# A change to a kernel

A Trainium2 kernel in Tile. Each change is traced through the code before it is run; then its result is given, and at the end why.

## The inputs

From the reference program:

~~~python
D_MODEL = 2048
BATCH = 1
SEQ = 256
DEPTH = 2
A_HEAD_DIM = 128
A_WIDTH = D_MODEL // 2
A_HEADS = A_WIDTH // A_HEAD_DIM
DILATED_BRANCHES = ((128, 1), (512, 4), (2048, 16))
BAND_BLOCK = 128
B_CHANNELS = D_MODEL - A_WIDTH
CONV_WIDTH = 31
C_HEADS = 4
C_V_WIDTH = D_MODEL
C_V_DIM = C_V_WIDTH // C_HEADS
C_QK_DIM = C_V_DIM // 2
C_QK_WIDTH = C_HEADS * C_QK_DIM
C_CHUNK = 64
FFN_HIDDEN = 4 * D_MODEL
DEEPNORM_ALPHA = (2 * DEPTH) ** 0.25
DEEPNORM_BETA = (8 * DEPTH) ** -0.25
LN_EPS = 1e-5
N_EVEN = (DEPTH + 1) // 2
N_ODD = DEPTH // 2
EVEN_IN_WIDTH = 3 * A_WIDTH + 2 * B_CHANNELS
ODD_IN_WIDTH = 2 * C_QK_WIDTH + 2 * C_V_WIDTH + 2 * C_HEADS
kernel_name = "dilated_conv_mlstm_deepnorm_hybrid"
_drawn_inputs = setup_inputs
def setup_inputs(seed: int = 0) -> dict:
    key = jax.random.key(seed)
    ks = iter(jax.random.split(key, 32))
    def nrm(shape, scale):
        return scale * jax.random.normal(next(ks), shape, jnp.float32)
    D = D_MODEL
    x = nrm((BATCH, SEQ, D), 1.0)
    even_col = jnp.ones((EVEN_IN_WIDTH,), jnp.float32).at[2 * A_WIDTH:3 * A_WIDTH].set(DEEPNORM_BETA)
    even_w_in = nrm((N_EVEN, D, EVEN_IN_WIDTH), D ** -0.5) * even_col
    even_conv_w = nrm((N_EVEN, CONV_WIDTH, B_CHANNELS), CONV_WIDTH ** -0.5)
    even_conv_b = nrm((N_EVEN, B_CHANNELS), 0.02)
    even_conv_ln_g = 1.0 + nrm((N_EVEN, B_CHANNELS), 0.05)
    even_conv_ln_b = nrm((N_EVEN, B_CHANNELS), 0.02)
    even_w_out = nrm((N_EVEN, D, D), D ** -0.5 * DEEPNORM_BETA)
    odd_col = jnp.ones((ODD_IN_WIDTH,), jnp.float32).at[2 * C_QK_WIDTH:2 * C_QK_WIDTH + C_V_WIDTH].set(DEEPNORM_BETA)
    odd_w_in = nrm((N_ODD, D, ODD_IN_WIDTH), D ** -0.5) * odd_col
    odd_igate_b = nrm((N_ODD, C_HEADS), 0.1)
    odd_fgate_b = jnp.linspace(3.0, 6.0, C_HEADS, dtype=jnp.float32)[None, :] + nrm((N_ODD, C_HEADS), 0.1)
    odd_norm_g = 1.0 + nrm((N_ODD, C_V_WIDTH), 0.05)
    odd_w_out = nrm((N_ODD, C_V_WIDTH, D), C_V_WIDTH ** -0.5 * DEEPNORM_BETA)
    mix_ln_g = 1.0 + nrm((DEPTH, D), 0.05)
    mix_ln_b = nrm((DEPTH, D), 0.02)
    ffn_w1 = nrm((DEPTH, D, FFN_HIDDEN), D ** -0.5 * DEEPNORM_BETA)
    ffn_w2 = nrm((DEPTH, FFN_HIDDEN, D), FFN_HIDDEN ** -0.5 * DEEPNORM_BETA)
    ffn_ln_g = 1.0 + nrm((DEPTH, D), 0.05)
    ffn_ln_b = nrm((DEPTH, D), 0.02)
    return {"x": x, "even_w_in": even_w_in, "even_conv_w": even_conv_w, "even_conv_b": even_conv_b,
            "even_conv_ln_g": even_conv_ln_g, "even_conv_ln_b": even_conv_ln_b, "even_w_out": even_w_out,
            "odd_w_in": odd_w_in, "odd_igate_b": odd_igate_b, "odd_fgate_b": odd_fgate_b,
            "odd_norm_g": odd_norm_g, "odd_w_out": odd_w_out, "mix_ln_g": mix_ln_g, "mix_ln_b": mix_ln_b,
            "ffn_w1": ffn_w1, "ffn_w2": ffn_w2, "ffn_ln_g": ffn_ln_g, "ffn_ln_b": ffn_ln_b}
def setup_inputs(seed=0):
    import zlib
    import numpy as np
    out = dict(_drawn_inputs(seed))
    spreads = {}
    factors = {'even_conv_b': 8.0,
     'even_conv_ln_g': 6.087,
     'even_conv_ln_b': 8.0,
     'odd_igate_b': 64.0,
     'odd_norm_g': 6.064}
    for name, (base, spread) in spreads.items():
        noise = np.random.default_rng([zlib.crc32(name.encode()), seed]).standard_normal(out[name].shape)
        drawn = base * np.exp(spread * noise) if base else spread * noise
        out[name] = __import__('jax').numpy.asarray(drawn.astype(out[name].dtype))
    for name, factor in factors.items():
        out[name] = (out[name] * factor).astype(out[name].dtype)
    return out
~~~

## The kernel

This version passes the check below.

~~~python
import math
from contextlib import ExitStack
import numpy as np
import concourse.bass as bass
import concourse.tile as tile
from concourse import mybir
from concourse._compat import with_exitstack
FT = mybir.dt.float32
FR = mybir.dt.float32r
I32 = mybir.dt.int32
AF = mybir.ActivationFunctionType
OP = mybir.AluOpType
D = 2048
T = 256
KT = D // 128
DEPTH = 2
ALPHA = float((2 * DEPTH) ** 0.25)
EPS = 1e-5
HID = 4 * D
TAPS = 31
NH = 8
EQ = float(128 ** -0.5)
NBUF = 8
XBUF = 4
RAWBUF = 4
SKEW = 6
HOLD = 4
MAGIC = float(0x5F3759DF - 0x00400000)
TAP_RATE = 1.72
GATE_AT = [64 * (k // 4) + 8 * (k % 4) for k in range(KT)]
GW = 64 * 3 + 24 + 128
class Group:
    def __init__(self, name, w, base, act, pairs):
        self.name, self.w, self.base, self.act, self.pairs = name, w, base, act, pairs
def stage_order(items, head, tail):
    n, d, order = len(items), SKEW, []
    lo = 0
    if head:
        lo = 8
        order += [(t, 0) for t in items[:d]]
        for i in range(lo - d):
            order += [(items[i], 1), (items[d + i], 0)]
        order += [(t, 1) for t in items[lo - d:lo]]
    hi = n - d if tail else n
    order += [(t, tb) for t in items[lo:hi] for tb in (0, 1)]
    return order + [(t, tb) for tb in (0, 1) for t in items[hi:]]
@with_exitstack
def trunk_kernel(ctx, tc, a, out):
    nc = tc.nc
    V, A, PE, SY = nc.vector, nc.scalar, nc.tensor, nc.sync
    const = ctx.enter_context(tc.tile_pool(name="const", bufs=1, side="left"))
    acts = ctx.enter_context(tc.tile_pool(name="acts", bufs=1, side="left"))
    wraw = ctx.enter_context(tc.tile_pool(name="wraw", bufs=RAWBUF, side="left"))
    wsplit = ctx.enter_context(tc.tile_pool(name="wsplit", bufs=NBUF, side="left"))
    stat = ctx.enter_context(tc.tile_pool(name="stat", bufs=4, side="left"))
    psum = ctx.enter_context(tc.tile_pool(name="psum", bufs=2, space=bass.MemoryType.PSUM))
    ctx.enter_context(tc.manual_schedule())
    act = {}
    for n in "AB":
        act[n] = (acts.tile([128, KT, T], FR, name=f"act{n}h"), acts.tile([128, KT, T], FR, name=f"act{n}l"))
    ident = const.tile([128, 128], FT, name="ident")
    ones = const.tile([128, 128], FT, name="ones")
    eps = const.tile([128, 2], FT, name="eps")
    groups = []
    for i, n in enumerate(("u0", "u1", "u2", "u3", "v0", "k0", "q0", "k1", "q1", "v1")):
        groups.append(Group("E" + n, "we_in", i * 8, "A", [(2 * j, 2 * j + 1) for j in range(8)]))
    for half in range(2):
        for n in range(4):
            groups.append(Group(f"EO{half}{n}", "we_out", (half * 4 + n) * 4, "B",
                                [(8 * half + 2 * j, 8 * half + 2 * j + 1) for j in range(4)]))
    full = [(2 * j, 2 * j + 1) for j in range(8)]
    def ffn(layer):
        for c in range(4):
            for n in range(4):
                groups.append(Group(f"F{layer}u{c}{n}", f"w1_{layer}", (c * 4 + n) * 8, "A", full))
            for n in range(4):
                groups.append(Group(f"F{layer}d{c}{n}", f"w2_{layer}", (c * 4 + n) * 8, "B", full))
    ffn(0)
    for i, n in enumerate(("k0", "q0", "v0", "v1", "o0", "o1", "k1", "q1", "v2", "v3", "o2", "o3")):
        groups.append(Group("D" + n, "wo_in", i * 8, "A", full))
    for n in range(4):
        groups.append(Group(f"DO{n}", "wo_out", n * 8, "B", full))
    ffn(1)
    tiles, stages = [], {}
    for g in groups:
        for i in range(len(g.pairs)):
            key = {"E": 0, "F0": 1, "D": 2, "F1": 3}[g.name[:1] if g.name[0] != "F" else g.name[:2]]
            stages.setdefault(key, []).append((g, len(tiles), i))
            tiles.append((g.w, g.base + i))
    steps = []
    for key in range(4):
        steps += stage_order(stages[key], key > 0, True)
    units = []
    last, first_use, start, end, when, seen = {}, {}, {}, {}, {}, {}
    for u, ((g, j, i), tb) in enumerate(steps):
        k = seen.get((g.name, tb), 0)
        seen[g.name, tb] = k + 1
        units.append((g, j, g.pairs[i], tb, k == 0, k == len(g.pairs) - 1))
        start.setdefault(g.name, u)
        first_use.setdefault(j, u)
        last[j] = when[g.name, i, tb] = end[g.name, tb] = u
    hold = set()
    tasks = {}
    def at(u, f, *args):
        tasks.setdefault(u, []).append((f, args))
    raws, hl = {}, {}
    state = {"raw": 0, "split": 0}
    extra = {"pool": None}
    slots = {"base": [], "extra": []}
    def load_one():
        j = state["raw"]
        if j < len(tiles):
            w, i = tiles[j]
            raws[j] = wraw.tile([128, 1024], FT, name="raw")
            if j == 0:
                for c in (slice(0, 512), slice(512, 1024)):
                    SY.dma_start(raws[j][:, c], a[w][i][:, c])
            else:
                SY.dma_start(raws[j], a[w][i])
            state["raw"] += 1
    def split_one(u):
        j = state["split"]
        if j == len(tiles) or (u in hold and first_use[j] > u + HOLD):
            return
        for k, pool, n in (("extra", extra["pool"], XBUF), ("base", wsplit, NBUF)):
            if pool is None:
                continue
            while slots[k] and last[slots[k][0]] < u:
                slots[k].pop(0)
            if len(slots[k]) < n:
                slots[k].append(j)
                break
        else:
            return
        r = raws.pop(j)
        h = pool.tile([128, 1024], FR, name="wh")
        l = pool.tile([128, 1024], FR, name="wl")
        for c in (slice(0, 512), slice(512, 1024)) if j == 0 else (slice(0, 1024),):
            A.activation(h[:, c], r[:, c], AF.Copy)
            V.tensor_tensor(l[:, c], r[:, c], h.bitcast(FT)[:, c], op=OP.subtract)
        hl[j] = (h, l)
        state["split"] += 1
        load_one()
    def open_extra():
        extra["s"] = ExitStack()
        extra["pool"] = extra["s"].enter_context(tc.tile_pool(name="wsplit2", bufs=XBUF, side="right"))
    def stop_extra():
        extra["pool"] = None
    def close_extra():
        extra["s"].close()
        slots["extra"].clear()
    def to_act(name, kt, tp, cols, src=None):
        h, l = act[name]
        A.activation(h[:, kt, cols], tp, AF.Copy)
        V.tensor_tensor(l[:, kt, cols], tp, h.bitcast(FT)[:, kt, cols], op=OP.subtract)
    def transpose4(src, width=4):
        tp = psum.tile([128, 512], FT, name="tp")
        for i in range(width):
            PE.transpose(tp[:, i * 128:(i + 1) * 128], src[:, i * 128:(i + 1) * 128], ident)
        return tp
    def rsqrt(v, n, pool, shape, tag):
        nh = pool.tile(shape, FT, name=tag + "nh")
        yi = pool.tile(shape, I32, name=tag + "yi")
        y = pool.tile(shape, FT, name=tag + "y")
        t = pool.tile(shape, FT, name=tag + "t")
        V.tensor_scalar(nh, v, EPS, -0.5, op0=OP.add, op1=OP.mult)
        V.tensor_scalar(yi, nh.bitcast(I32), 0x7FFFFFFF, 1, op0=OP.bitwise_and, op1=OP.logical_shift_right)
        V.tensor_scalar(y.bitcast(I32), yi, -1.0, MAGIC, op0=OP.mult, op1=OP.add)
        for _ in range(3):
            if n == 1:
                V.scalar_tensor_tensor(t, y, nh, y, op0=OP.mult, op1=OP.mult)
            else:
                V.tensor_tensor(t, y, y, op=OP.mult)
                V.tensor_tensor(t, t, nh, op=OP.mult)
            V.scalar_tensor_tensor(y, t, 1.5, y, op0=OP.add, op1=OP.mult)
        return y
    xh, xl = act["A"]
    def load_x(i):
        r = wraw.tile([128, 1024], FT, name="raw")
        for c in (slice(0, 512), slice(512, 1024)) if i == 0 else (slice(0, 1024),):
            SY.dma_start(r[:, c], a["xt"][i][:, c])
        return r
    def split_x(i, r):
        n = 2 if i == 0 else 4
        for k in range(0, 4, n):
            s = slice(4 * i + k, 4 * i + k + n)
            r3 = r[:, k * T:(k + n) * T].rearrange("p (k t) -> p k t", t=T)
            A.activation(xh[:, s, :], r3, AF.Copy)
            V.tensor_tensor(xl[:, s, :], r3, xh.bitcast(FT)[:, s, :], op=OP.subtract)
    r = load_x(0)
    load_one()
    split_x(0, r)
    for i in range(1, 4):
        r = load_x(i)
        split_one(0)
        load_one()
        split_x(i, r)
        split_one(0)
    while state["raw"] < state["split"] + RAWBUF:
        load_one()
    SY.dma_start(ident, a["ident"])
    V.memset(ones, 1.0 / 1024.0)
    V.memset(eps, EPS)
    def warm(f):
        A.activation(eps[:, 1:2], eps[:, 0:1], f)
    cstack = ctx.enter_context(ExitStack())
    conv_p = cstack.enter_context(tc.tile_pool(name="convp", bufs=1, side="left"))
    astack = ExitStack()
    att_p = astack.enter_context(tc.tile_pool(name="attp", bufs=1, side="right"))
    box = {}
    PAD = TAPS - 1
    hT = conv_p.tile([128, 8, PAD + T], FT, name="hT")
    cv = conv_p.tile([128, 8, T], FT, name="cv")
    cpar = conv_p.tile([128, 8, TAPS + 3], FT, name="cpar")
    def even_consts():
        SY.dma_start(cpar, a["cpar"])
        V.memset(hT[:, :, 0:PAD], 0.0)
    at(0, even_consts)
    def glu(acc, i, tb):
        sg = conv_p.tile([128, 256], FT, name="c1", bufs=4)
        gl = conv_p.tile([128, 256], FT, name="c2", bufs=4)
        A.activation(sg, acc[:, 256:], AF.Sigmoid)
        V.tensor_tensor(gl, acc[:, :256], sg, op=OP.mult)
        box["glu", i, tb] = gl
    def glu_t(i, tb):
        tp = transpose4(box.pop(("glu", i, tb)), 2)
        A.activation(hT[:, 2 * i:2 * i + 2, PAD + tb * 128:PAD + (tb + 1) * 128],
                     tp[:, :256].rearrange("p (c t) -> p c t", t=128), AF.Copy)
    def tap(ct, k):
        w = cpar[:, ct, k:k + 1]
        if k == 0:
            V.tensor_scalar(cv[:, ct, :], hT[:, ct, 0:T], w, cpar[:, ct, TAPS:TAPS + 1],
                            op0=OP.mult, op1=OP.add)
        else:
            V.scalar_tensor_tensor(cv[:, ct, :], hT[:, ct, k:k + T], w, cv[:, ct, :],
                                   op0=OP.mult, op1=OP.add)
    posts = {}
    for i in range(4):
        posts[f"Eu{i}"] = lambda acc, tb, u, i=i: (at(u + 1, glu, acc, i, tb), at(u + 7, glu_t, i, tb))
    pos = 0.0
    for i in range(4):
        pos = max(pos, end[f"Eu{i}", 1] + 9)
        for k in range(TAPS):
            for ct in (2 * i, 2 * i + 1):
                at(int(pos), tap, ct, k)
                pos += 1.0 / TAP_RATE
    conv_end = int(pos) + 1
    def conv_mean(lo, hi):
        if lo == 0:
            box["cm"] = psum.tile([128, 512], FT, name="sd")
        for ct in range(lo, hi):
            PE.matmul(box["cm"][:, :T], ones, cv[:, ct, :], start=ct == 0, stop=ct == 7)
    def conv_center(ct):
        V.tensor_tensor(cv[:, ct, :], cv[:, ct, :], box["cm"][:, :T], op=OP.subtract)
        sq = conv_p.tile([128, T], FT, name="c1", bufs=4)
        A.activation(sq, cv[:, ct, :], AF.Square)
        box["sq", ct] = sq
    def conv_var(ct):
        if ct == 0:
            box["cvar"] = psum.tile([128, 512], FT, name="sd")
        PE.matmul(box["cvar"][:, :T], ones, box.pop(("sq", ct)), start=ct == 0, stop=ct == 7)
    def conv_rstd():
        box["crs"] = rsqrt(box.pop("cvar")[:, :T], 0, conv_p, [128, T], "c")
    def conv_norm(ct):
        dn = conv_p.tile([128, T], FT, name="c2", bufs=4)
        V.tensor_tensor(dn, cv[:, ct, :], box["crs"], op=OP.mult)
        box["cz", ct] = dn
    def conv_silu(ct):
        dn = box["cz", ct]
        A.activation(dn, dn, AF.Silu, scale=cpar[:, ct, TAPS + 1:TAPS + 2], bias=cpar[:, ct, TAPS + 2:TAPS + 3])
        A.activation(act["B"][0][:, 8 + ct, :], dn, AF.Copy)
    def conv_low(ct):
        dn = box.pop(("cz", ct))
        h, l = act["B"]
        V.tensor_tensor(l[:, 8 + ct, :], dn, h.bitcast(FT)[:, 8 + ct, :], op=OP.subtract)
    u = conv_end + 1
    at(min(u, max(u - 3, start["EO00"] + 5)), conv_mean, 0, 6)
    at(u, conv_mean, 6, 8)
    at(u + 1, warm, AF.Silu)
    for ct in range(8):
        at(u + 2 + ct // 2, conv_center, ct)
        at(u + 4 + ct // 2, conv_var, ct)
    at(u + 9, conv_rstd)
    for ct in range(8):
        at(u + 12 + ct, conv_norm, ct)
        at(u + 13 + ct, conv_silu, ct)
        at(u + 14 + ct, conv_low, ct)
    conv_done = u + 26
    assert u + 18 <= start["EO10"], (conv_end, u, start["EO10"])
    qT, kT, vv = {}, {}, {}
    def evac(acc, key, tb, scale):
        s = att_p.tile([128, 512], FT, name="stg", bufs=2)
        A.activation(s, acc, AF.Copy, scale=scale)
        box["stg", key, tb] = s
    def evac_t(key, tb, store, pool, tag):
        tp = transpose4(box.pop(("stg", key, tb)))
        if tb == 0:
            store[key] = pool.tile([128, 4, T], FT, name=tag)
        A.activation(store[key][:, :, tb * 128:(tb + 1) * 128], tp.rearrange("p (c t) -> p c t", t=128), AF.Copy)
    def v_evac(acc, key, tb, pool, store, bufs):
        if tb == 0:
            store[key] = pool.tile([128, 2, 512], FT, name="vv", bufs=bufs)
        A.activation(store[key][:, tb, :], acc, AF.Copy)
    for i in range(2):
        posts[f"Eq{i}"] = lambda acc, tb, u, i=i: (at(u + 1, evac, acc, ("q", i), tb, EQ),
                                                   at(u + 4, evac_t, ("q", i), tb, qT, att_p, "qT"))
        posts[f"Ek{i}"] = lambda acc, tb, u, i=i: (at(u + 1, evac, acc, ("k", i), tb, 1.0),
                                                   at(u + 5, evac_t, ("k", i), tb, kT, att_p, "kT"))
        posts[f"Ev{i}"] = lambda acc, tb, u, i=i: at(u + 1, v_evac, acc, i, tb, att_p, vv, 2)
    def bias_load(h):
        b = att_p.tile([128, 384], FT, name="bias", bufs=3)
        SY.dma_start(b, a["abias"][h])
        box["bias", h] = b
    def scores(h):
        i, j = divmod(h, 4)
        q, k = qT["q", i], kT["k", i]
        s = psum.tile([128, 512], FT, name="sd")
        PE.matmul(s[:, 0:128], q[:, j, 0:128], k[:, j, 0:128], start=True, stop=True)
        PE.matmul(s[:, 128:384], q[:, j, 128:256], k[:, j, 0:256], start=True, stop=True)
        b = box.pop(("bias", h))
        p = att_p.tile([128, 384], FT, name="P", bufs=4)
        nm = stat.tile([128, 2], FT, name="nm")
        sm = stat.tile([128, 2], FT, name="sm")
        rs = stat.tile([128, 2], FT, name="rs")
        for tb, c in ((0, slice(0, 128)), (1, slice(128, 384))):
            V.tensor_tensor_reduce(out=p[:, c], in0=s[:, c], in1=b[:, c], scale=-1.0, scalar=3.0e38,
                                   op0=OP.add, op1=OP.min, accum_out=nm[:, tb:tb + 1])
        for tb, c in ((0, slice(0, 128)), (1, slice(128, 384))):
            A.activation(p[:, c], p[:, c], AF.Exp, scale=-1.0, bias=nm[:, tb:tb + 1], accum_out=sm[:, tb:tb + 1])
        box["P", h] = (p, sm, rs)
    def soft_scale(h):
        p, sm, rs = box["P", h]
        V.reciprocal(rs, sm)
        for tb, c in ((0, slice(0, 128)), (1, slice(128, 384))):
            A.activation(p[:, c], p[:, c], AF.Copy, scale=rs[:, tb:tb + 1])
        box["P", h] = p
    def p_t(h):
        tp = transpose4(box.pop(("P", h)), 3)
        pt = att_p.tile([128, 384], FT, name="PT", bufs=5)
        A.activation(pt[:, 0:256], tp[:, 0:256], AF.Copy)
        A.activation(pt[:, 256:384], tp[:, 256:384], AF.Copy)
        box["PT", h] = pt
    def pv(h):
        i, j = divmod(h, 4)
        pt, v = box.pop(("PT", h)), vv[i]
        o = psum.tile([128, 512], FT, name="sd")
        c = slice(j * 128, (j + 1) * 128)
        PE.matmul(o[:, 0:256], v[:, 0, c], pt[:, 0:256], start=True, stop=False)
        PE.matmul(o[:, 128:256], v[:, 1, c], pt[:, 256:384], start=False, stop=True)
        to_act("B", h, o[:, :T], slice(0, T))
    at(start["Ek0"], warm, AF.Exp)
    u = start["Ek1"] + 5
    for h in range(4):
        at(u + 2 * h - 3, bias_load, h)
        at(u + 2 * h, scores, h)
        at(u + 2 * h + 2, soft_scale, h)
        at(u + 2 * h + 7, p_t, h)
        at(u + 2 * h + 10, pv, h)
    u = start["Ev1"] + 5
    for h in range(4, 8):
        at(u + (h - 4) - 3, bias_load, h)
        at(u + 3 * (h - 4) // 2, scores, h)
        at(u + 3 * (h - 4) // 2 + 2, soft_scale, h)
        at(u + 3 * (h - 4) // 2 + 6, p_t, h)
        at(start["EO00"] + 2 + (h - 4), pv, h)
    res = {}
    rstack = ctx.enter_context(ExitStack())
    fstack = {}
    def open_res():
        astack.close()
        rp = rstack.enter_context(tc.tile_pool(name="resp", bufs=1, side="right"))
        res["x"] = rp.tile([128, 2, D], FT, name="xres")
        for n in range(4):
            for tb in range(2):
                c = slice(n * 512, (n + 1) * 512)
                at(start["EO00"] + 7 + 4 * n, SY.dma_start, res["x"][:, tb, c], a["xres"][tb][:, c])
    at(start["EO00"] + 6, open_res)
    def open_ffn(g, b, u):
        st = ExitStack()
        p = st.enter_context(tc.tile_pool(name="ffnp", bufs=1, side="left"))
        fstack["s"], fstack["p"] = st, p
        load_gb(g, b, u)
    def load_gb(g, b, u):
        p = fstack["p"]
        box["g"] = p.tile([128, D], FT, name="gB")
        box["b"] = p.tile([128, D], FT, name="bB")
        for n in range(4):
            for k, (name, t) in enumerate(((g, box["g"]), (b, box["b"]))):
                src = a[name]
                at(u + 4 * n + 2 * k, SY.dma_start, t[:, n * 512:(n + 1) * 512],
                   bass.AP(tensor=src.tensor, offset=src.offset + n * 512, ap=[[0, 128], [1, 512]]))
    def conv_close():
        cstack.close()
        open_extra()
        open_ffn("mg0", "mb0", conv_done + 1)
    at(conv_done + 1, conv_close)
    stats = {}
    def z_add(acc, n, tb, scale, fin):
        c = res["x"][:, tb, n * 512:(n + 1) * 512]
        if scale:
            V.scalar_tensor_tensor(c, c, ALPHA, acc, op0=OP.mult, op1=OP.add)
        else:
            V.tensor_tensor(c, c, acc, op=OP.add)
        if fin:
            if n == 0:
                stats[tb] = stat.tile([128, 4, 6], FT, name="bns")
            V.bn_stats(out=stats[tb][:, n, :], in_=c)
    def ln_stats(tb):
        mv = stat.tile([128, 2], FT, name="mv")
        sd = stat.tile([128, 1], FT, name="lnsd")
        nh = stat.tile([128, 1], FT, name="lnh")
        y = stat.tile([128, 1], FT, name="lny")
        t = stat.tile([128, 1], FT, name="lnt")
        V.bn_aggr(out=mv, in_=stats[tb])
        A.activation(sd, mv[:, 1:2], AF.Sqrt, bias=eps[:, 0:1])
        V.tensor_scalar(nh, mv[:, 1:2], EPS, -0.5, op0=OP.add, op1=OP.mult)
        V.reciprocal(y, sd)
        V.scalar_tensor_tensor(t, y, nh, y, op0=OP.mult, op1=OP.mult)
        V.scalar_tensor_tensor(y, t, 1.5, y, op0=OP.add, op1=OP.mult)
        box["mean", tb] = mv[:, 0:1]
        box["rstd", tb] = y
    def ln_apply(tb, n):
        s = slice(n * 512, (n + 1) * 512)
        c = res["x"][:, tb, s]
        V.scalar_tensor_tensor(c, c, box["mean", tb], box["g"][:, s], op0=OP.subtract, op1=OP.mult)
        V.scalar_tensor_tensor(c, c, box["rstd", tb], box["b"][:, s], op0=OP.mult, op1=OP.add)
    def ln_t(tb, n):
        tp = transpose4(res["x"][:, tb, n * 512:(n + 1) * 512])
        to_act("A", slice(4 * n, 4 * n + 4), tp.rearrange("p (c t) -> p c t", t=128),
               slice(tb * 128, (tb + 1) * 128))
    def ln_out(tb, n):
        SY.dma_start(out[tb * 128:(tb + 1) * 128, n * 512:(n + 1) * 512], res["x"][:, tb, n * 512:(n + 1) * 512])
    def layer_norm(tb, u, nxt, final=False):
        at(u + 1, ln_stats, tb)
        if final:
            for n in range(4):
                at(u + 2, ln_apply, tb, n)
                at(u + 2, ln_out, tb, n)
            return
        if tb == 0:
            at(u - 1, warm, AF.Sqrt)
            hold.update(range(u, when[nxt, 6, 1]))
        for n in range(4):
            need = when[nxt, 2 * n, tb]
            at(u + 1 + n, ln_apply, tb, n)
            at(max(u + 2 + n, min(u + 4 + 2 * n, need - 1)), ln_t, tb, n)
    def relu2(acc, tb):
        r = fstack["p"].tile([128, 512], FT, name="rl", bufs=3)
        A.activation(r, acc, AF.Relu)
        A.activation(r, r, AF.Square)
        box["rl", tb] = r
    def relu2_t(n, tb):
        tp = transpose4(box.pop(("rl", tb)))
        to_act("B", slice(4 * n, 4 * n + 4), tp.rearrange("p (c t) -> p c t", t=128),
               slice(tb * 128, (tb + 1) * 128))
    for half in range(2):
        for n in range(4):
            def p(acc, tb, u, half=half, n=n):
                at(u + 1, z_add, acc, n, tb, half == 0, half == 1)
                if (half, n) == (1, 3):
                    layer_norm(tb, u, "F0u00")
            posts[f"EO{half}{n}"] = p
    for layer in range(2):
        for c in range(4):
            for n in range(4):
                def p(acc, tb, u, n=n):
                    at(u + 1, relu2, acc, tb)
                    at(u + 4, relu2_t, n, tb)
                posts[f"F{layer}u{c}{n}"] = p
                def p(acc, tb, u, layer=layer, c=c, n=n):
                    at(u + 1, z_add, acc, n, tb, c == 0, c == 3)
                    if (c, n) == (3, 3):
                        layer_norm(tb, u, "Dk0", final=layer == 1)
                posts[f"F{layer}d{c}{n}"] = p
        at(start[f"F{layer}u10"], load_gb, f"fg{layer}", f"fb{layer}", start[f"F{layer}u10"])
    odd = {}
    def open_odd():
        fstack["s"].close()
        st = ExitStack()
        odd["s"] = st
        p = odd["p"] = st.enter_context(tc.tile_pool(name="oddp", bufs=1, side="left"))
        odd["gw"] = p.tile([128, GW], FT, name="gw")
        odd["gwh"] = p.tile([128, GW], FR, name="gwh")
        odd["gwl"] = p.tile([128, GW], FR, name="gwl")
        odd["gb"] = p.tile([4, 2], FT, name="gbias")
        odd["sel"] = p.tile([4, 4, 128], FT, name="sel")
        odd["mask"] = p.tile([128, 384], FT, name="mask")
        SY.dma_start(odd["gw"], a["gw"])
        for n in ("gb", "sel", "mask"):
            SY.dma_start(odd[n], a[n])
        A.activation(odd["gwh"], odd["gw"], AF.Copy)
        V.tensor_tensor(odd["gwl"], odd["gw"], odd["gwh"].bitcast(FT), op=OP.subtract)
    at(start["Dk0"], stop_extra)
    at(start["Dk0"] + 15, close_extra)
    at(start["Dk0"] + 15, open_odd)
    def gates(k0):
        if k0 == 0:
            odd["gp"] = psum.tile([128, 512], FT, name="sd")
        o = odd["gp"][:, :T]
        h, l = act["A"]
        for kt in range(k0, k0 + 4):
            w = slice(GATE_AT[kt], GATE_AT[kt] + 128)
            PE.matmul(o, odd["gwh"][:, w], h[:, kt, :], start=kt == 0, stop=False)
            PE.matmul(o, odd["gwh"][:, w], l[:, kt, :], start=False, stop=False)
            PE.matmul(o, odd["gwl"][:, w], h[:, kt, :], start=False, stop=kt == KT - 1)
    def small(n):
        return odd["p"].tile([4, T], FT, name="g_" + n)
    def gates_act():
        ig, z, e, s, zero = small("ig"), small("z"), small("e"), small("s"), small("zero")
        odd["ig"], odd["z"], odd["e"], odd["sp"], odd["zero"] = ig, z, e, s, zero
        V.memset(zero, 0.0)
        A.activation(ig, odd["gp"][0:4, :T], AF.Copy)
        A.activation(z, odd["gp"][32:36, :T], AF.Copy)
        V.tensor_scalar(ig, ig, odd["gb"][:, 0:1], None, op0=OP.add)
        V.tensor_scalar(z, z, odd["gb"][:, 1:2], None, op0=OP.add)
        V.scalar_tensor_tensor(e, z, -1.0, z, op0=OP.mult, op1=OP.max)
        A.activation(e, e, AF.Exp, scale=-1.0)
        A.activation(s, e, AF.Ln, bias=1.0)
    def gates_scan():
        ig, z, e, s, zero = (odd[n] for n in ("ig", "z", "e", "sp", "zero"))
        V.scalar_tensor_tensor(z, z, 0.0, s, op0=OP.min, op1=OP.subtract)
        b, aa, mm, nm = small("b"), small("a"), small("M"), small("nm")
        V.tensor_tensor_scan(b, z, zero, 0.0, op0=OP.add, op1=OP.add)
        V.tensor_tensor(aa, ig, b, op=OP.subtract)
        V.tensor_tensor_scan(mm, aa, zero, 0.0, op0=OP.max, op1=OP.max)
        V.tensor_tensor(nm, b, mm, op=OP.add)
        odd["a"], odd["M"], odd["m"] = aa, mm, nm
    def gates_back():
        tp = psum.tile([128, 512], FT, name="tp")
        for tb in range(2):
            PE.transpose(tp[:, tb * 4:tb * 4 + 4], odd["a"][:, tb * 128:(tb + 1) * 128], ident[0:4, 0:4])
            PE.transpose(tp[:, 8 + tb * 4:8 + tb * 4 + 4], odd["m"][:, tb * 128:(tb + 1) * 128], ident[0:4, 0:4])
        odd["aT"] = odd["p"].tile([128, 8], FT, name="aT")
        odd["em"] = odd["p"].tile([128, 8], FT, name="em")
        V.tensor_copy(odd["aT"], tp[:, 0:8])
        A.activation(odd["em"], tp[:, 8:16], AF.Exp, scale=-1.0)
    def decay(h):
        p = psum.tile([128, 512], FT, name="sd")
        PE.matmul(p[:, 0:256], odd["sel"][:, h, :], odd["M"], start=True, stop=True)
        PE.matmul(p[:, 256:384], odd["sel"][:, h, :], odd["M"][:, 128:256], start=True, stop=True)
        w = odd["p"].tile([128, 384], FT, name="wd", bufs=2)
        V.tensor_tensor(w, odd["mask"], p[:, :384], op=OP.subtract)
        A.activation(w[:, 0:256], w[:, 0:256], AF.Exp, bias=odd["aT"][:, h:h + 1])
        A.activation(w[:, 256:384], w[:, 256:384], AF.Exp, bias=odd["aT"][:, 4 + h:5 + h])
        box["wd", h] = w
    def sqk(h):
        i, j = divmod(h, 2)
        q, k = odd["qT"]["q", i], odd["kT"]["k", i]
        s = psum.tile([128, 512], FT, name="sd")
        for d in range(2):
            PE.matmul(s[:, 0:256], k[:, 2 * j + d, 0:128], q[:, 2 * j + d, :], start=d == 0, stop=d == 1)
        for d in range(2):
            PE.matmul(s[:, 256:384], k[:, 2 * j + d, 128:256], q[:, 2 * j + d, 128:256], start=d == 0, stop=d == 1)
        w = box["wd", h]
        V.tensor_tensor(w, w, s[:, :384], op=OP.mult)
    SW = ((0, slice(0, 128)), (1, slice(128, 256)), (1, slice(256, 384)))
    def den(h):
        w = box["wd", h]
        p = psum.tile([128, 512], FT, name="tp")
        PE.matmul(p[:, 0:1], w[:, 0:128], odd["one"], start=True, stop=True)
        PE.matmul(p[:, 1:2], w[:, 128:256], odd["one"], start=True, stop=False)
        PE.matmul(p[:, 1:2], w[:, 256:384], odd["one"], start=False, stop=True)
        n, r = stat.tile([128, 2], FT, name="dn"), stat.tile([128, 2], FT, name="dr")
        V.tensor_copy(n, p[:, 0:2])
        V.scalar_tensor_tensor(n, n, -1.0, n, op0=OP.mult, op1=OP.max)
        V.tensor_tensor(n, n, odd["em"].rearrange("p (t h) -> p t h", h=4)[:, :, h], op=OP.max)
        V.reciprocal(r, n)
        box["r", h] = r
    def norm_load(h):
        g = odd["p"].tile([128, 512], FT, name="ng", bufs=2)
        src = a["ng"]
        SY.dma_start(g, bass.AP(tensor=src.tensor, offset=src.offset + h * 512, ap=[[0, 128], [1, 512]]))
        box["ng", h] = g
    def num(h, tb):
        w, v = box["wd", h], odd["v"][h]
        p = psum.tile([128, 512], FT, name="sd")
        if tb == 0:
            PE.matmul(p, w[:, 0:128], v[:, 0, :], start=True, stop=True)
        else:
            PE.matmul(p, w[:, 128:256], v[:, 0, :], start=True, stop=False)
            PE.matmul(p, w[:, 256:384], v[:, 1, :], start=False, stop=True)
        bs, mv = stat.tile([128, 6], FT, name="obs"), stat.tile([128, 2], FT, name="omv")
        V.bn_stats(out=bs, in_=p)
        V.bn_aggr(out=mv, in_=bs)
        hn = odd["p"].tile([128, 512], FT, name="hn", bufs=4)
        V.scalar_tensor_tensor(hn, p, mv[:, 0:1], box["ng", h], op0=OP.subtract, op1=OP.mult)
        r = box["r", h][:, tb:tb + 1]
        rv = stat.tile([128, 1], FT, name="orv")
        V.scalar_tensor_tensor(rv, r, mv[:, 1:2], r, op0=OP.mult, op1=OP.mult)
        y = rsqrt(rv, 1, stat, [128, 1], "ln")
        s = stat.tile([128, 1], FT, name="os", bufs=6)
        V.tensor_tensor(s, y, r, op=OP.mult)
        box["hn", h, tb] = (hn, s)
    def gate_out(acc, h, tb):
        sg = odd["p"].tile([128, 512], FT, name="sg", bufs=2)
        A.activation(sg, acc, AF.Sigmoid)
        hn, s = box["hn", h, tb]
        V.scalar_tensor_tensor(hn, hn, s, sg, op0=OP.mult, op1=OP.mult)
    def gate_out_t(h, tb):
        hn, s = box.pop(("hn", h, tb))
        tp = transpose4(hn)
        to_act("B", slice(4 * h, 4 * h + 4), tp.rearrange("p (c t) -> p c t", t=128),
               slice(tb * 128, (tb + 1) * 128))
    odd["qT"], odd["kT"], odd["v"] = {}, {}, {}
    def odd_evac(acc, key, tb, scale):
        s = odd["p"].tile([128, 512], FT, name="stg", bufs=2)
        A.activation(s, acc, AF.Copy, scale=scale)
        box["stg", key, tb] = s
    for i in range(2):
        def p(acc, tb, u, i=i):
            at(u + 1, odd_evac, acc, ("q", i), tb, 1.0 / 16.0)
            at(u + 3, lambda: evac_t(("q", i), tb, odd["qT"], odd["p"], "qT"))
        posts[f"Dq{i}"] = p
        def p(acc, tb, u, i=i):
            d = max(u + 1, start["Dk0"] + 16)
            at(d, odd_evac, acc, ("k", i), tb, 1.0)
            at(d + 2, lambda: evac_t(("k", i), tb, odd["kT"], odd["p"], "kT"))
        posts[f"Dk{i}"] = p
    for h in range(4):
        def p(acc, tb, u, h=h):
            at(u + 1, lambda: v_evac(acc, h, tb, odd["p"], odd["v"], 2))
        posts[f"Dv{h}"] = p
        def p(acc, tb, u, h=h):
            at(u + 1, gate_out, acc, h, tb)
            at(u + 3, gate_out_t, h, tb)
        posts[f"Do{h}"] = p
    def odd_one():
        odd["one"] = odd["p"].tile([128, 1], FT, name="one")
        V.memset(odd["one"], 1.0)
    u = start["Dq0"]
    at(u, odd_one)
    for k in range(4):
        at(u + 3 + k, gates, 4 * k)
    at(u + 7, gates_act)
    at(u + 10, gates_scan)
    at(u + 15, gates_back)
    for i in range(2):
        u = start[f"Dv{2 * i}"]
        for j in range(2):
            h = 2 * i + j
            at(u + 2 + 2 * j, decay, h)
            at(u + 6 + 2 * j, sqk, h)
            at(u + 9 + 2 * j, den, h)
            at(u + 8 + 2 * j, norm_load, h)
            for tb in range(2):
                at(end[f"Dv{h}", 1] + 3 + 2 * tb, num, h, tb)
    def close_odd():
        odd["s"].close()
        open_extra()
        open_ffn("mg1", "mb1", start["DO0"] + 6)
    at(start["DO0"] + 6, close_odd)
    for n in range(4):
        def p(acc, tb, u, n=n):
            at(u + 1, z_add, acc, n, tb, True, True)
            if n == 3:
                layer_norm(tb, u, "F1u00")
        posts[f"DO{n}"] = p
    accs = {}
    n_units = len(units)
    def run_tasks(u):
        i = 0
        while i < len(tasks.get(u, [])):
            f, args = tasks[u][i]
            f(*args)
            i += 1
    for u, (g, j, kts, tb, fst, lst) in enumerate(units):
        run_tasks(u)
        split_one(u)
        if fst:
            accs[g.name, tb] = psum.tile([128, 512], FT, name="acc", bufs=4)
        acc = accs[g.name, tb]
        h, l = act[g.act]
        wh, wl = hl[j]
        c = slice(tb * 128, (tb + 1) * 128)
        for kk, kt in enumerate(kts):
            w = slice(kk * 512, (kk + 1) * 512)
            s0, s1 = fst and kk == 0, lst and kk == 1
            PE.matmul(acc, h[:, kt, c], wh[:, w], start=s0, stop=False)
            PE.matmul(acc, h[:, kt, c], wl[:, w], start=False, stop=False)
            PE.matmul(acc, l[:, kt, c], wh[:, w], start=False, stop=s1)
        if lst:
            posts[g.name](acc, tb, u)
    for u in range(n_units, n_units + 16):
        run_tasks(u)
    fstack["s"].close()
    close_extra()
def _tiles(w, kpairs=None):
    k, n = w.shape
    t = w.reshape(k // 256, 2, 128, n // 512, 512).transpose(3, 0, 2, 1, 4)
    return np.ascontiguousarray(t).reshape(-1, 128, 1024)
def _bias_table():
    t = np.arange(T)[:, None]
    s = np.arange(T)[None, :]
    d = t - s
    mult = np.zeros((T, T))
    for window, dil in ((128, 1), (512, 4), (2048, 16)):
        mult += (d >= 0) & (d % dil == 0) & (d <= window)
    tab = np.empty((NH, 128, 384), np.float32)
    for h in range(NH):
        slope = 2.0 ** (-8.0 * (h + 1) / NH)
        b = np.where(mult > 0, -slope * d + np.log(np.maximum(mult, 1)), -1e30)
        tab[h, :, :128] = b[:128, :128]
        tab[h, :, 128:] = b[128:, :]
    return tab
def _mask():
    s = np.arange(128)[:, None]
    t = np.arange(256)[None, :]
    m = np.where(s <= t, 0.0, -1e30)
    return np.concatenate([m, m[:, :128]], 1).astype(np.float32)
def kernel(**inputs):
    import concourse.bacc as _bacc
    from concourse.bass_utils import run_bass_kernel_spmd as _run
    i = {k: np.asarray(v) for k, v in inputs.items()}
    x = i["x"].reshape(T, D)
    arr = {}
    arr["ident"] = np.eye(128, dtype=np.float32)
    arr["xt"] = x.T.reshape(4, 4, 128, T).transpose(0, 2, 1, 3).reshape(4, 128, 1024)
    arr["xres"] = x.reshape(2, 128, D)
    w = i["even_w_in"][0]
    q, k, v, ua, ug = (w[:, c * 1024:(c + 1) * 1024] for c in range(5))
    cols = []
    for n in range(4):
        cols += [ua[:, n * 256:(n + 1) * 256], ug[:, n * 256:(n + 1) * 256]]
    cols += [v[:, :512], k[:, :512], q[:, :512], k[:, 512:], q[:, 512:], v[:, 512:]]
    arr["we_in"] = _tiles(np.concatenate(cols, 1))
    w = i["even_w_out"][0]
    arr["we_out"] = np.concatenate([_tiles(w[:1024]), _tiles(w[1024:])], 0)
    par = np.concatenate([i["even_conv_w"][0], i["even_conv_b"], i["even_conv_ln_g"], i["even_conv_ln_b"]], 0)
    arr["cpar"] = par.reshape(TAPS + 3, 8, 128).transpose(2, 1, 0)
    arr["abias"] = _bias_table()
    w = i["odd_w_in"][0]
    q, k, v, o, gt = w[:, :1024], w[:, 1024:2048], w[:, 2048:4096], w[:, 4096:6144], w[:, 6144:]
    cols = [k[:, :512], q[:, :512], v[:, :1024], o[:, :1024], k[:, 512:], q[:, 512:], v[:, 1024:], o[:, 1024:]]
    arr["wo_in"] = _tiles(np.concatenate(cols, 1))
    gw = np.zeros((128, GW), np.float32)
    for n, c in enumerate(GATE_AT):
        gw[:, c:c + 4] = gt[n * 128:(n + 1) * 128, :4]
        gw[:, c + 32:c + 36] = gt[n * 128:(n + 1) * 128, 4:]
    arr["gw"] = gw
    arr["gb"] = np.stack([i["odd_igate_b"][0], i["odd_fgate_b"][0]], 1)
    sel = np.zeros((4, 4, 128), np.float32)
    for h in range(4):
        sel[h, h] = 1.0
    arr["sel"] = sel
    arr["mask"] = _mask()
    arr["ng"] = i["odd_norm_g"][0]
    arr["wo_out"] = _tiles(i["odd_w_out"][0])
    for n in range(DEPTH):
        arr[f"w1_{n}"] = _tiles(i["ffn_w1"][n])
        w2 = i["ffn_w2"][n]
        arr[f"w2_{n}"] = np.concatenate([_tiles(w2[c * 2048:(c + 1) * 2048]) for c in range(4)], 0)
        arr[f"mg{n}"], arr[f"mb{n}"] = i["mix_ln_g"][n], i["mix_ln_b"][n]
        arr[f"fg{n}"], arr[f"fb{n}"] = i["ffn_ln_g"][n], i["ffn_ln_b"][n]
    nc = _bacc.Bacc("TRN2", target_bir_lowering=False, num_devices=1, dynamic_dma_scratch_size=1024)
    arrays, aps = {}, {}
    for n, v in arr.items():
        arrays["in_" + n] = np.ascontiguousarray(v)
        aps[n] = nc.dram_tensor("in_" + n, v.shape, mybir.dt.from_np(v.dtype), kind="ExternalInput").ap()
    out = nc.dram_tensor("out_0", (T, D), FT, kind="ExternalOutput").ap()
    with tile.TileContext(nc) as tc:
        trunk_kernel(tc, aps, out)
    r = _run(nc, [arrays], core_ids=[0])
    return r.results[0]["out_0"].reshape(1, T, D)
~~~

## The check

Each version is built for the chip and then run in the instruction-level simulator with its race detector on. The run must end, and the outputs must be finite and agree with the reference within bounds. A version can fail by a data race, a semaphore race, a deadlock, NaN or inf, wrong values, a read of memory that it has not written, or a refusal by the build. The simulator fills memory that was never written with NaN and refuses most reads of bytes that still belong to an earlier tile. Tile gives a tile its slot at its first write; tiles of one tag take their slots in the order in which the code first writes them, while other ready work may be reordered; a deadlock over slots is found when the kernel is built.

## Change 1, to the kernel above

~~~diff
--- before.py
+++ after.py
@@ -26,7 +26,8 @@
 SKEW = 6
 HOLD = 4
 MAGIC = float(0x5F3759DF - 0x00400000)
-TAP_RATE = 1.72
+P = dict(vm=11, rs=11, cn=13, cs=16, cl=16, m1=-4, m2=0, cc=1, cv=3, s0=5, sp0=2, sc0=0, pt0=6, pv0=12,
+         s1=6, sp1=1, sc1=2, pt1=8, pv1=2, pvs=2, eq=4, ek=5, gl=7, rate=1.72)
 GATE_AT = [64 * (k // 4) + 8 * (k % 4) for k in range(KT)]
 GW = 64 * 3 + 24 + 128
 class Group:
@@ -215,7 +216,8 @@
     def even_consts():
         SY.dma_start(cpar, a["cpar"])
         V.memset(hT[:, :, 0:PAD], 0.0)
-    at(0, even_consts)
+    at(1, even_consts)
+    at(4, warm, AF.Sigmoid)
     def glu(acc, i, tb):
         sg = conv_p.tile([128, 256], FT, name="c1", bufs=4)
         gl = conv_p.tile([128, 256], FT, name="c2", bufs=4)
@@ -236,14 +238,14 @@
                                    op0=OP.mult, op1=OP.add)
     posts = {}
     for i in range(4):
-        posts[f"Eu{i}"] = lambda acc, tb, u, i=i: (at(u + 1, glu, acc, i, tb), at(u + 7, glu_t, i, tb))
+        posts[f"Eu{i}"] = lambda acc, tb, u, i=i: (at(u + 1, glu, acc, i, tb), at(u + P["gl"], glu_t, i, tb))
     pos = 0.0
     for i in range(4):
-        pos = max(pos, end[f"Eu{i}", 1] + 9)
+        pos = max(pos, end[f"Eu{i}", 1] + P["gl"] + 2)
         for k in range(TAPS):
             for ct in (2 * i, 2 * i + 1):
                 at(int(pos), tap, ct, k)
-                pos += 1.0 / TAP_RATE
+                pos += 1.0 / P["rate"]
     conv_end = int(pos) + 1
     def conv_mean(lo, hi):
         if lo == 0:
@@ -256,9 +258,15 @@
         A.activation(sq, cv[:, ct, :], AF.Square)
         box["sq", ct] = sq
     def conv_var(ct):
+        sq = box.pop(("sq", ct))
         if ct == 0:
-            box["cvar"] = psum.tile([128, 512], FT, name="sd")
-        PE.matmul(box["cvar"][:, :T], ones, box.pop(("sq", ct)), start=ct == 0, stop=ct == 7)
+            box["sum"] = conv_p.tile([128, T], FT, name="csum")
+            V.tensor_copy(box["sum"], sq)
+            return
+        V.tensor_tensor(box["sum"], box["sum"], sq, op=OP.add)
+    def conv_var_mean():
+        box["cvar"] = psum.tile([128, 512], FT, name="sd")
+        PE.matmul(box["cvar"][:, :T], ones, box.pop("sum"), start=True, stop=True)
     def conv_rstd():
         box["crs"] = rsqrt(box.pop("cvar")[:, :T], 0, conv_p, [128, T], "c")
     def conv_norm(ct):
@@ -274,19 +282,20 @@
         h, l = act["B"]
         V.tensor_tensor(l[:, 8 + ct, :], dn, h.bitcast(FT)[:, 8 + ct, :], op=OP.subtract)
     u = conv_end + 1
-    at(min(u, max(u - 3, start["EO00"] + 5)), conv_mean, 0, 6)
-    at(u, conv_mean, 6, 8)
+    at(min(u + P["m2"], max(u + P["m1"], start["EO00"] + 5)), conv_mean, 0, 6)
+    at(u + P["m2"], conv_mean, 6, 8)
     at(u + 1, warm, AF.Silu)
     for ct in range(8):
-        at(u + 2 + ct // 2, conv_center, ct)
-        at(u + 4 + ct // 2, conv_var, ct)
-    at(u + 9, conv_rstd)
+        at(u + P["cc"] + ct // 2, conv_center, ct)
+        at(u + P["cv"] + ct // 2, conv_var, ct)
+    at(u + P["vm"], conv_var_mean)
+    at(u + P["rs"], conv_rstd)
     for ct in range(8):
-        at(u + 12 + ct, conv_norm, ct)
-        at(u + 13 + ct, conv_silu, ct)
-        at(u + 14 + ct, conv_low, ct)
-    conv_done = u + 26
-    assert u + 18 <= start["EO10"], (conv_end, u, start["EO10"])
+        at(u + P["cn"] + ct, conv_norm, ct)
+        at(u + P["cs"] + ct, conv_silu, ct)
+        at(u + P["cl"] + ct, conv_low, ct)
+    conv_done = u + P["cl"] + 9
+    assert u + P["cl"] - 2 <= start["EO10"], (conv_end, u, start["EO10"])
     qT, kT, vv = {}, {}, {}
     def evac(acc, key, tb, scale):
         s = att_p.tile([128, 512], FT, name="stg", bufs=2)
@@ -303,9 +312,9 @@
         A.activation(store[key][:, tb, :], acc, AF.Copy)
     for i in range(2):
         posts[f"Eq{i}"] = lambda acc, tb, u, i=i: (at(u + 1, evac, acc, ("q", i), tb, EQ),
-                                                   at(u + 4, evac_t, ("q", i), tb, qT, att_p, "qT"))
+                                                   at(u + P["eq"], evac_t, ("q", i), tb, qT, att_p, "qT"))
         posts[f"Ek{i}"] = lambda acc, tb, u, i=i: (at(u + 1, evac, acc, ("k", i), tb, 1.0),
-                                                   at(u + 5, evac_t, ("k", i), tb, kT, att_p, "kT"))
+                                                   at(u + P["ek"], evac_t, ("k", i), tb, kT, att_p, "kT"))
         posts[f"Ev{i}"] = lambda acc, tb, u, i=i: at(u + 1, v_evac, acc, i, tb, att_p, vv, 2)
     def bias_load(h):
         b = att_p.tile([128, 384], FT, name="bias", bufs=3)
@@ -349,20 +358,22 @@
         PE.matmul(o[:, 128:256], v[:, 1, c], pt[:, 256:384], start=False, stop=True)
         to_act("B", h, o[:, :T], slice(0, T))
     at(start["Ek0"], warm, AF.Exp)
-    u = start["Ek1"] + 5
+    u = start["Ek1"] + P["s0"]
     for h in range(4):
-        at(u + 2 * h - 3, bias_load, h)
-        at(u + 2 * h, scores, h)
-        at(u + 2 * h + 2, soft_scale, h)
-        at(u + 2 * h + 7, p_t, h)
-        at(u + 2 * h + 10, pv, h)
-    u = start["Ev1"] + 5
+        v = u + P["sp0"] * h
+        at(v - 3, bias_load, h)
+        at(v, scores, h)
+        at(v + P["sc0"], soft_scale, h)
+        at(v + P["pt0"], p_t, h)
+        at(v + P["pv0"], pv, h)
+    u = start["Ev1"] + P["s1"]
     for h in range(4, 8):
-        at(u + (h - 4) - 3, bias_load, h)
-        at(u + 3 * (h - 4) // 2, scores, h)
-        at(u + 3 * (h - 4) // 2 + 2, soft_scale, h)
-        at(u + 3 * (h - 4) // 2 + 6, p_t, h)
-        at(start["EO00"] + 2 + (h - 4), pv, h)
+        v = u + P["sp1"] * (h - 4) // 2
+        at(v - 5, bias_load, h)
+        at(v, scores, h)
+        at(v + P["sc1"], soft_scale, h)
+        at(v + P["pt1"], p_t, h)
+        at(start["EO00"] + P["pv1"] + P["pvs"] * (h - 4) // 2, pv, h)
     res = {}
     rstack = ctx.enter_context(ExitStack())
     fstack = {}
~~~

### Trace

1. Diff, in order.
- `TAP_RATE` becomes dict `P`; `rate` stays 1.72.
- `even_consts` moves from unit 0 to 1, and `warm, AF.Sigmoid` is added at 4 (`eps`).
- The glu offset becomes `P["gl"]`=7, and the tap start uses `gl + 2`.
- `conv_var` now sums squares into a new SBUF tile `csum` [128,256] fp32; `conv_var_mean` makes the one "sd" PSUM tile and the one matmul.
- Conv tasks get new offsets (`cm`, `cvar`, tags c1, c2, act B tiles 8..15); `conv_done` and the assert change.
- `eq`, `ek` keep 4 and 5.
- Attention offsets change for both halves (tags bias, P, PT, sd, tp), with `bias_load` at `v - 5` for heads 4..7.

2. Unit numbers. Stage 0 has 80+32=112 items, tail only. Start values: Eu0 0, Ev0 64, Ek0 80, Eq0 96, Ek1 112, Eq1 128, Ev1 144, EO00 160, EO10 192. `pos` begins at 15+9=24, and 248 taps at 1.72 add 144.19, giving 168.19. The other maxima (40, 56, 72) stay below `pos`. So `conv_end`=169, u=170. The assert is 170+16-2=184 <= 192, true.

3. Early tasks. `even_consts` at 1 writes `cpar` and hT[0:30]. The first `glu_t` is at 14+7=21 and the first tap at 24, both later. `warm` at 4 reads eps[:,0:1], set by `V.memset(eps, EPS)` before the unit loop. Closed.

4. Mean. `conv_mean(0,6)` runs at min(170, max(166,165))=166; taps of ct 0..5 end near 132. `conv_mean(6,8)` runs at 170; the last tap is at 167. Does the long-lived `cm` collide with `pv` on "sd" (2 bufs)? `pv` of heads 4..7 runs at 160+2+2*(h-4)//2 = 162,163,164,165, all before 166. `cm` is last read by `conv_center(7)` at 171+3=174. `cvar` appears at 181 and is read at 181; registration puts `conv_var_mean` before `conv_rstd`.

5. Squares. Centers: 171,171,172,172,173,173,174,174. Vars: 173,173,...,176,176. Does c1 (4 bufs) overflow? At 173 the registration order is var0, var1, center4, center5, because the loop registers ct 0 and 1 first. So sq0 and sq1 are read before sq4 and sq5 are created. At 174 the same holds for var2, var3 before center6, center7. var4..7 drain at 175 and 176.

6. New operands. `V.tensor_copy(box["sum"], sq)` is the first write of `csum`, at ct 0; the seven later adds read it after that. All are fp32 in SBUF on VectorE. The matmul `ones` (1/1024) times the sum, `start=True, stop=True`, writes 256 columns, 1 KiB of one bank, and equals the earlier eight-matmul sum up to rounding. With `start` it overwrites, so stale written-bits do not matter. Reading `cvar` from V as the single PSUM input is legal; the Trainium skill's PSUM page permits one PSUM tensor input per VectorE instruction.

7. Norm chain. norm ct at 183+ct, silu at 186+ct, low at 186+ct, with silu registered before low. c2 (4 bufs): dn0 at 183, dn1 at 184, dn2 at 185; at 186 the order is silu0, low0, norm3. At most four live. The last: norm7 at 190, silu7 and low7 at 193. EO10 reads kt 8,9 at 192 (written 186,187), 10,11 at 194 (188,189), 14,15 at 198 (192,193). Every write is emitted before its read. `conv_done`=195, `conv_close` at 196 is after 193, and it opens ffnp and queues its loads at 196 onward; the run_tasks loop picks up appended work at 196.

8. Space. convp grows from 30720 to 31744 bytes. Left: const about 1056, acts 65536, wraw 16384, wsplit 65536, stat about 2500, convp 31744, giving about 182756. attp on the right: stg 4096, qT 4096, kT 4096, vv 8192, bias 4608, P 6144, PT 7680 = 38912. The total is near 221668 of 229376 minus 1024 scratch = 228352. About 6.5 KiB remains, so it fits.

9. First attention half. v=117,119,121,123. q0/k0 transposes end at 115 and 100. bias at 114,116,118,120: at most two pending. Scores and `soft_scale` share a unit in that order. p_t at 123..129, pv at 129..135; P has 4 bufs, PT 5. k1 overwrites kT (1 buf) first at 126+5=131, and q1 overwrites qT at 146, both after scores(3) at 123. `pv(3)` at 135 precedes vv[1] at 159 and that has its own buffer.

10. Second half. v = 150+(h-4)//2 = 150,150,151,151. q1 transposes at 146,147 and k1 at 131,132 are earlier. soft_scale 152..153, p_t 158..159, pv 162..165 are ordered. EO00 reads kt 4,5 at 164 and 6,7 at 166, after pv at 162,163 and 164,165.

11. bias in this half: loads at 145,145,146,146, but bufs=3 and the first reader is scores(4) at 150. Four tiles are wanted before one is released; earlier the fourth load came after scores(4) in unit 149. Does this make a cycle? The DMA of bias 7 waits for the VectorE reads of bias 4. Those need bias 4 (already loaded), q1, k1, and PE work up to unit 150. If SY stands still behind bias 7, later weight loads stand too. At unit 146 the matmuls use tile 73; splits run up to 8 slots on, and raws 4 beyond. A split in units 147..150 consumes a raw whose DMA was emitted about four splits, eight units, earlier. So nothing up to scores(4) needs a DMA behind bias 7. No cycle.

12. Would building in emission order refuse this anyway? The prologue answers. At i=3: before it raw=7, split=4 (3 live). `load_x(3)` makes 4, `split_one` keeps 4 (split=5, raw=8), then `load_one` makes w8: x3,w5,w6,w7,w8 = 5 live over RAWBUF=4, and the release by `split_x(3)` is emitted later. The passing kernel therefore already has a first write emitted before the release of its slot, on the same SY queue. The late DMA waits while other engines proceed. Bias 7 has the same form.

13. Names. `P` is module level and no local rebinds it; the other "P" uses are strings. The loop variable `v` is rebound in the kernel body, but `pv`, `num` and `rsqrt` each have their own local. `TAP_RATE` has no remaining use.

14. Weighing. No unwritten read, dead slot or wrong sum was found. The riskiest new access is the bias 7 load over a slot still held by bias 4; it is closed by scores(4) depending on nothing behind that DMA, and by the five-on-four prologue pattern. A slot deadlock at build is the residual risk. The forecast is a pass.

Verdict before the run: it passes the check (chance of passing: 85 in 100).

### Result

The version passed the check.

## Why change 1 passed

A near version deadlocked:

~~~text
DeadlockException: Deadlock detected!
Tile raw_2414 (needed by I-2415, InstDMACopy from kernel.py::119) is waiting for a slot of tag 'raw' (without tag= or offset=, a tile's tag is its name) of pool 'wraw' (bufs=4); all of that tag's slots are held by raw_2303, raw_2334, raw_2356, raw_2383.
Tile c1_2408 (needed by I-2409, InstActivation from kernel.py::257) is waiting for a slot of tag 'c1' (without tag= or offset=, a tile's tag is its name) of pool 'convp' (bufs=4); all of that tag's slots are held by c1_2374, c1_2392, c1_2395, c1_2405.
If the tiles on a line above must be live at the same time, raise bufs= for their tag or give some of them another tag.
[cut]
~~~

From that version to this one (the hunks that bear on the fault; 5 others are left out):

~~~diff
--- before.py
+++ after.py
@@ -260,10 +261,11 @@
         sq = box.pop(("sq", ct))
         if ct == 0:
-            box["sum"] = sq
+            box["sum"] = conv_p.tile([128, T], FT, name="csum")
+            V.tensor_copy(box["sum"], sq)
             return
         V.tensor_tensor(box["sum"], box["sum"], sq, op=OP.add)
-        if ct == 7:
-            box["cvar"] = psum.tile([128, 512], FT, name="sd")
-            PE.matmul(box["cvar"][:, :T], ones, box.pop("sum"), start=True, stop=True)
+    def conv_var_mean():
+        box["cvar"] = psum.tile([128, 512], FT, name="sd")
+        PE.matmul(box["cvar"][:, :T], ones, box.pop("sum"), start=True, stop=True)
     def conv_rstd():
         box["crs"] = rsqrt(box.pop("cvar")[:, :T], 0, conv_p, [128, T], "c")
~~~

The easiest place to break is tag `c1` (`bufs=4`) during the squares. `box["sum"] = conv_p.tile([128, T], FT, name="csum")` with `V.tensor_copy(box["sum"], sq)` gives the running sum its own slot, so sq0 is released at ct 0. In unit 173 var0 and var1 are emitted before center4 and center5, leaving sq2 and sq3 live, so sq4 and sq5 fit.

The near version wrote `box["sum"] = sq`, which kept sq0's slot until the matmul at ct 7. Its unit offsets are not printed; if its centers and vars were two units apart, as they are before and after change 1, then at center5 the slots were held by sq0, sq2, sq3 and sq4. That fits the message: `c1_2408`, needed by an `InstActivation`, waits for a slot, with four holders. The slot of sq2 frees only at var2, one unit later on VectorE.

The likely cycle is this. The Square blocks ScalarE's in-order stream. The `A.activation(h[:, c], r[:, c], AF.Copy)` of the next split stands behind it. VectorE's subtract for that split waits for the copy and stands before var2. The unsplit raws then keep their slots, which is the `raw_2414` line.

On a chip. No chip run of this version is shown, and a pass in the simulator leaves that open.

The trace in hindsight. The forecast was right. Step 5 decided it, with step 6 naming `csum`'s first write: sq0 and sq1 are released before sq4 and sq5 exist. It did not spell out that a sum kept in sq0 would need a fifth slot. Recounted: last tap in unit 167, `convp` 31744 bytes, about 6.5 KiB free, and five raws live on four slots at i=3. The pass settles step 14's doubt about bias 7, whose fourth load is emitted before scores(4) releases bias 4. It also settles the approximate space sum of step 8.

To carry over. When a running sum replaces per-tile consumers, check whether it lives in a rotating tag's tile. Count that tag's live tiles, in emission order, until the sum is last read, and see whether the release stands behind the waiting engine.
